# A change to a kernel

A Trainium2 kernel in raw Bass. Each change is traced through the code before it is run; then its result is given, and at the end why.

## The inputs

From the reference program:

~~~python
D_MODEL = 1024
BATCH = 1
SEQ = 512
DEPTH = 1
HEAD_DIM = 64
N_HEADS_SB = 8
N_HEADS_FOX = 8
D_SB = N_HEADS_SB * HEAD_DIM
D_FOX = N_HEADS_FOX * HEAD_DIM
D_FF = 2816
CONV_WIDTH = 3
Q_BLOCK = 128
LN_EPS = 1e-5
DEEPNORM_ALPHA = (2.0 * DEPTH) ** 0.25
DEEPNORM_BETA = (8.0 * DEPTH) ** -0.25
FORGET_BIAS_MEAN = 3.0
SPLIT_SIZES = (D_SB, D_SB, D_SB, D_FOX, D_FOX, D_FOX, N_HEADS_FOX, D_MODEL, D_MODEL)
SPLIT_POINTS = tuple(int(v) for v in np.cumsum(SPLIT_SIZES)[:-1])
N_IN = int(sum(SPLIT_SIZES))
kernel_name = 'hybrid_stickbreak_fox_convglu_deepnorm'
_drawn_inputs = setup_inputs
def setup_inputs(seed: int = 0) -> dict:
    key = jax.random.key(seed)
    ks = jax.random.split(key, 16)
    f32 = jnp.float32
    x = jax.random.normal(ks[0], (BATCH, SEQ, D_MODEL), f32)
    col_scale = np.ones((N_IN,), np.float32)
    bounds = (0,) + SPLIT_POINTS + (N_IN,)
    for idx in (2, 5):
        col_scale[bounds[idx]:bounds[idx + 1]] = DEEPNORM_BETA
    bias_offset = np.zeros((N_IN,), np.float32)
    bias_offset[bounds[6]:bounds[7]] = FORGET_BIAS_MEAN
    w_in = jax.random.normal(ks[1], (DEPTH, D_MODEL, N_IN), f32) * D_MODEL ** -0.5 * jnp.asarray(col_scale)
    b_in = 0.02 * jax.random.normal(ks[2], (DEPTH, N_IN), f32) + jnp.asarray(bias_offset)
    w_proj_sb = jax.random.normal(ks[3], (DEPTH, D_SB, D_MODEL), f32) * D_SB ** -0.5 * DEEPNORM_BETA
    w_proj_fox = jax.random.normal(ks[4], (DEPTH, D_FOX, D_MODEL), f32) * D_FOX ** -0.5 * DEEPNORM_BETA
    w_out = jax.random.normal(ks[5], (DEPTH, D_MODEL, D_MODEL), f32) * D_MODEL ** -0.5 * DEEPNORM_BETA
    ln1_g = 1.0 + 0.02 * jax.random.normal(ks[6], (DEPTH, D_MODEL), f32)
    ln1_b = 0.02 * jax.random.normal(ks[7], (DEPTH, D_MODEL), f32)
    w_up = jax.random.normal(ks[8], (DEPTH, D_MODEL, 2 * D_FF), f32) * D_MODEL ** -0.5
    w_conv = jax.random.normal(ks[9], (DEPTH, CONV_WIDTH, D_FF), f32) * CONV_WIDTH ** -0.5
    b_conv = 0.02 * jax.random.normal(ks[10], (DEPTH, D_FF), f32)
    w_down = jax.random.normal(ks[11], (DEPTH, D_FF, D_MODEL), f32) * D_FF ** -0.5 * DEEPNORM_BETA
    ln2_g = 1.0 + 0.02 * jax.random.normal(ks[12], (DEPTH, D_MODEL), f32)
    ln2_b = 0.02 * jax.random.normal(ks[13], (DEPTH, D_MODEL), f32)
    return {'x': x, 'w_in': w_in, 'b_in': b_in, 'w_proj_sb': w_proj_sb,
            'w_proj_fox': w_proj_fox, 'w_out': w_out, 'ln1_g': ln1_g, 'ln1_b': ln1_b,
            'w_up': w_up, 'w_conv': w_conv, 'b_conv': b_conv, 'w_down': w_down,
            'ln2_g': ln2_g, 'ln2_b': ln2_b}
def setup_inputs(seed=0):
    import zlib
    import numpy as np
    out = dict(_drawn_inputs(seed))
    spreads = {}
    factors = {'ln1_b': 2.741, 'b_conv': 8.0, 'ln2_g': 2.892, 'ln2_b': 2.747}
    for name, (base, spread) in spreads.items():
        noise = np.random.default_rng([zlib.crc32(name.encode()), seed]).standard_normal(out[name].shape)
        drawn = base * np.exp(spread * noise) if base else spread * noise
        out[name] = __import__('jax').numpy.asarray(drawn.astype(out[name].dtype))
    for name, factor in factors.items():
        out[name] = (out[name] * factor).astype(out[name].dtype)
    return out
~~~

## The kernel

This version passes the check below. Parts that the changes do not touch are left out, as marked.

~~~python
import concourse.bass as bass
from concourse import mybir
from contextlib import ExitStack
P = 128
D_MODEL = 1024
SEQ = 512
HEAD_DIM = 64
D_SB = 512
D_FOX = 512
N_FORGET = 8
D_FF = 2816
CONV_WIDTH = 3
LN_EPS = 1e-5
ALPHA = 2.0 ** 0.25
KB = D_MODEL // P
SB = SEQ // P
FB = D_FF // P
# ... lines 18 to 37 left out
FILLS = fills_of_halves()
# ... lines 39 to 49 left out
        last = fill_banks[-1][-1]
# ... lines 51 to 54 left out
FILL_BANKS, MIXED_BANKS = banks_of_halves()
QK_BLOCK = {(h // 2 + 1, index): FIRST[h] + k for h in range(HALVES) for k, (kind, index) in enumerate(FILLS[h])
            if kind == "qk"}
N_MERGE = FIRST[HALVES]
N_UP = N_MERGE + KB
N_DOWN = N_UP + 2 * FB
# ... lines 61 to 66 stand in the diff
COL_CW = COL_F + 1
COL_CB = COL_CW + CONV_WIDTH * FB
COL_SEL = COL_CB + FB
COL_MASK = COL_SEL + 6
N_COLS = COL_MASK + N_FORGET
KEY_OFF = [0, 640, 1024, 512]
QUERY_OFF = [896, 1024, 512, 0]
FLAT = 1280
MASKED = ([(768, 2)], [(384, 1), (1152, 1)])
def layer(nc, xT, x_tok, w_stream, w_out, cols, rows, square, out):
    f32, f32r, bf16 = mybir.dt.float32, mybir.dt.float32r, mybir.dt.bfloat16
    ACT, ALU, AX = mybir.ActivationFunctionType, mybir.AluOpType, mybir.AxisListType
    ds = bass.ds
    K = 1024
    area_w = (nc.sbuf_base + 63) // 64 * 64
    area_x, area_o, area_g = area_w + 32 * K, area_w + 64 * K, area_w + 96 * K
    area_a, area_c = area_w + 128 * K, area_w + 198 * K
    assert area_c + 5952 + 4 * K <= nc.sbuf_usable_end
    def at(name, shape, dt, offset):
        return nc.alloc_sbuf_tensor_at(name, shape, dt, offset=offset)
    w_raw = at("w_raw", [P, W_SLOTS, 1024], f32, area_w)
    w_lo = at("w_lo", [P, W_SLOTS, 1024], f32r, area_w)
    w_hi = at("w_hi", [P, W_SLOTS, 1024], f32r, area_w + 16 * K)
# ... lines 90 to 100 left out
    x1T_hi = at("x1T_hi", [P, KB, SEQ], f32r, area_o)
    x1T_lo = at("x1T_lo", [P, KB, SEQ], f32r, area_o + 16 * K)
# ... lines 103 to 132 left out
    o_sum = [at("sb_o_sum", [P, SEQ], f32, area_a + 64 * K), at("fx_o_sum", [P, SEQ], f32, area_a + 56 * K)]
    fx_p = at("fx_p", [P, FLAT], f32, area_a + 54 * K)
    fx_hi = at("fx_hi", [P, FLAT], f32r, area_a + 54 * K)
    fx_lo = at("fx_lo", [P, FLAT], f32r, area_a + 59 * K)
    vb_row = at("vb_row", [P, 1024], f32, area_a + 44 * K)
    sq_raw = at("sq_raw", [P, 3, P], f32, area_a + 54 * K)
    wout_hi = at("wout_hi", [P, KB, D_MODEL], f32r, area_a)
    wout_raw = at("wout_raw", [P, KB, D_MODEL], f32, area_a + 32 * K)
    wout_lo = at("wout_lo", [P, KB, D_MODEL], f32r, area_a + 32 * K)
    mg_t = at("mg_t", [P, 2, SEQ], f32, area_a + 64 * K)
    warm = at("warm", [P, SEQ], bf16, area_a)
# ... lines 144 to 149 stand in the diff
    ident_bf = at("ident_bf", [P, P], bf16, area_c + 2624 + 1536)
    mask_bf = at("mask_bf", [P, 2, P], bf16, area_c + 2624 + 1792)
    sb_mask = at("sb_mask", [P, 2, P], f32, area_c + 2624 + 512)
    fx_mask = at("fx_mask", [P, SEQ], f32, area_g + 26 * K)
    small = area_c + 2624 + 2816
    q_bias = at("q_bias", [P, 4 * PAIRS], f32, small)
# ... lines 156 to 167 left out
    def plain(ap):
        return ap.bitcast(f32)
    with ExitStack() as ctx:
        ps = ctx.enter_context(nc.psum_tensor("ps", [P, 8 * 512], f32))
        def bank(i):
            return ps[:, 512 * i:512 * (i + 1)]
        SB_PS, FX_PS = 0, 3 * 512
        def sem(name):
            return ctx.enter_context(nc.semaphore(name))
        raw_in = [sem(f"raw_in{i}") for i in range(W_SLOTS)]
# ... lines 178 to 186 left out
        hi_ready, lo_ready = sem("hi_ready"), sem("lo_ready")
        wout_hi_done, wout_split = sem("wout_hi_done"), sem("wout_split")
        block_done = sem("block_done")
# ... lines 190 to 214 left out
        mg_a, mg_b, mg_sum, mg_hi, merged = sem("mg_a"), sem("mg_b"), sem("mg_sum"), sem("mg_hi"), sem("merged")
        out_done = sem("out_done")
        ln_added, ln_stated, ln_aggred, ln_vared = sem("ln_added"), sem("ln_stated"), sem("ln_aggred"), sem("ln_vared")
        ln_logged, ln_rooted, ln_newton, ln_halved, ln_scale = (sem("ln_logged"), sem("ln_rooted"), sem("ln_newton"),
                                                                sem("ln_halved"), sem("ln_scale"))
        ln_gained, ln_done = sem("ln_gained"), sem("ln_done")
# ... lines 221 to 230 stand in the diff
        def other_rows(e):
            return rows_of(1 - e)
        def high_of(j, e):
            r = rows_of(e)
            return (sb_q, sb_k, fx_q)[j][e][r, :] if j < 3 else k_bias_rows[r, e, :]
        def f_columns(tile, half_):
# ... lines 237 to 242 stand in the diff
        def _(sp):
            def load(n, slot):
                sp.dma_start(w_raw[:, slot, :], w_stream[ds(n, 1), :, :].rearrange("o p c -> p (o c)")
                             if not isinstance(n, int) else w_stream[n, :, :]).then_inc(raw_in[slot], 16)
            def load_x(k):
                sp.dma_start(xT_raw[:, k, :], xT[k, :, :]).then_inc(x_in[k], 16)
            sp.dma_start(xT_raw[:, 0, :], xT[0, :, :]).then_inc(x_in[0], 16)
            sp.dma_start(w_raw[:, 0, 0:512], w_stream[0, :, 0:512]).then_inc(first_in, 16)
            sp.dma_start(w_raw[:, 0, 512:1024], w_stream[0, :, 512:1024]).then_inc(raw_in[0], 16)
# ... lines 252 to 256 left out
            sp.dma_start(col[:], cols).then_inc(const_in, 16)
            sp.dma_start(ident[:], square[:, 0, :]).then_inc(const_in, 16)
            sp.dma_start(sq_raw[:], square).then_inc(const_in, 16)
            sp.dma_start(vb_row[:], rows[0, :].partition_broadcast(P)).then_inc(vb_in, 16)
            def load_row(r):
                sp.dma_start(ln_rows[:, r, :], rows[1 + r, :].partition_broadcast(P)).then_inc(row_in[r], 16)
            def load_when_free(n):
                sp.wait_ge(block_done, n - (W_SLOTS - 1))
                load(n, n % W_SLOTS)
            def stack(b):
                for e in range(2):
                    own, other = rows_of(e), other_rows(e)
                    q, k = (sb_q[e], sb_k[e]) if b == 0 else (fx_q[e], fx_k[e])
                    k_other = k_lo[own, :] if b == 0 else k_bias_rows[own, e, :]
                    sp.dma_start(plain(q[other, :]), plain(q[own, :])).then_inc(stack_in[b], 16)
                    sp.dma_start(plain(k[other, :]), plain(k_other)).then_inc(stack_in[b], 16)
            for n in range(W_SLOTS, N_PAIR + 3):
                load_when_free(n)
                if n == N_PAIR + 2:
                    sp.wait_ge(qk_split, 2)
                    stack(0)
            for h in range(HALVES):
                pair = (h + 1) // 2
                for k in range(len(FILLS[h])):
                    load_when_free(FIRST[h] + 3 + k)
                    if h % 2 == 0 and k == 0:
                        sp.wait_ge(qk_split, pair * 4 + 4)
                        stack(1)
                    if h % 2 == 1 and h < TAIL and k == 2:
                        sp.wait_ge(qk_split, pair * 4 + 2)
                        stack(0)
            load_when_free(N_MERGE + 3)
            sp.wait_ge(fx_mixed, HALVES)
            for k in range(KB):
                if k == 3:
                    sp.wait_ge(o_split[0], HALVES)
                    sp.wait_ge(o_split[1], HALVES)
                sp.dma_start(wout_raw[:, k, :], w_out[P * k:P * (k + 1), :]).then_inc(wout_in[k], 16)
                if k % 2 == 1:
                    load_when_free(N_MERGE + 4 + k // 2)
            for s in range(SB):
                load_when_free(N_UP + s)
                sp.wait_ge(merged, FREE_MERGE + 2 * s + 2)
                sp.dma_start(x1[:, s, :], x_tok[P * s:P * (s + 1), :]).then_inc(tok_in[s], 16)
# ... lines 301 to 309 stand in the diff
            for r in range(2, 4):
                load_row(r)
            sp.wait_ge(block_done, N_DOWN)
            for k in range(RESIDENT):
                sp.dma_start(r_raw[:, k, :], w_stream[N_RESIDENT + k, :, :]).then_inc(last_in[k], 16)
            n_loop = (N_RESIDENT - N_DOWN - 4) // 4
            with sp.Fori(0, n_loop) as i:
                for j in range(4):
                    sp.wait_ge(block_done, 4 * i + (N_DOWN + 1 + j))
                    load(4 * i + (N_DOWN + 4 + j), (N_DOWN + j) % 4)
            for n in range(N_DOWN + 4 + 4 * n_loop, N_RESIDENT):
                load_when_free(n)
            for s in range(SB):
                for half_ in range(2):
                    cs = slice(512 * half_, 512 * (half_ + 1))
                    sp.wait_ge(ln_done, 2 * (SB + s) + half_ + 1)
                    sp.dma_start(out[P * s:P * (s + 1), cs], x1[:, s, cs]).then_inc(stored, 16)
            sp.wait_ge(stored, 16 * 2 * SB)
        @block.gpsimd
        def _(pool):
            def low(n, slot):
                pool.wait_ge(hi_ready, n + 1)
                for half_ in range(2):
                    cs = slice(512 * half_, 512 * (half_ + 1))
                    lo = nc.gpsimd.tensor_tensor(w_lo[:, slot, cs], w_raw[:, slot, cs], plain(w_hi[:, slot, cs]),
                                                 ALU.subtract)
                lo.then_inc(lo_ready, 1)
            def v_low(pair):
                for b in range(2):
                    pool.wait_ge(v_hi_done, pair * 2 + (b + 1))
                    nc.gpsimd.tensor_tensor(v_parts[:, b, :, :, 1, :], v_of_pair(pair, b),
                                            plain(v_parts[:, b, :, :, 0, :]), ALU.subtract).then_inc(v_split, 1)
# ... lines 342 to 346 left out
            pool.wait_ge(hi_ready, N_F + 1)
            nc.gpsimd.tensor_tensor(f_columns(w_hi, 1), f_columns(w_raw, 1), plain(f_columns(w_hi, 0)),
                                    ALU.subtract).then_inc(lo_ready, 1)
# ... lines 350 to 352 left out
            for h in range(HALVES):
                for n in range(FIRST[h] + 3, FIRST[h + 1] + 3):
                    if n <= N_MERGE:
                        low(n, n % 4)
                    if h % 2 == 0 and n == FIRST[h] + 3:
                        v_low(h // 2)
            low(N_MERGE + 1, (N_MERGE + 1) % 4)
            with pool.Fori(0, 2) as i:
                for j in range(4):
                    d = 4 * i + j
                    low(4 * i + (N_MERGE + 2 + j), (N_MERGE + 2 + j) % 4)
                    pool.wait_ge(wout_hi_done, d + 1)
                    row_block = (slice(None), ds(d, 1))
                    nc.gpsimd.tensor_tensor(wout_lo[row_block].rearrange("p o c -> p (o c)"),
# ... lines 367 to 377 stand in the diff
                nc.gpsimd.tensor_tensor(r_lo[:, k, :], r_raw[:, k, :], plain(r_hi[:, k, :]),
                                        ALU.subtract).then_inc(lo_ready, 1)
        @block.scalar
        def _(act):
            def table(index):
                act.add_instruction(mybir.InstLoadActFuncSet(
                    name=nc.get_next_instruction_name(), act_func_set_id=index,
                    engine=mybir.EngineType.Activation))
            def arrived(n, slot, turn):
                act.wait_ge(raw_in[slot], turn * 16 + 16)
            def high(n, slot, turn, used):
                arrived(n, slot, turn)
                if used is not None:
                    act.wait_ge(block_done, used)
                nc.scalar.activation(w_hi[:, slot, :], w_raw[:, slot, :], ACT.Copy).then_inc(hi_ready, 1)
            def high_in_order(n):
                high(n, n % 4, n // 4, n - 3 if n >= 4 else None)
            table(SET_LN_EXP)
            for k in range(KB):
                act.wait_ge(x_in[k], 16)
                nc.scalar.activation(xT_hi[:, k, :], xT_raw[:, k, :], ACT.Copy).then_inc(xhi_ready, 1)
# ... lines 399 to 402 left out
                nc.scalar.activation(w_hi[:, 0, 512:1024], w_raw[:, 0, 512:1024], ACT.Copy).then_inc(hi_ready, 1)
            arrived(N_F, N_F % 4, N_F // 4)
            act.wait_ge(block_done, N_F - 3)
            nc.scalar.activation(f_columns(w_hi, 0), f_columns(w_raw, 0), ACT.Copy).then_inc(hi_ready, 1)
# ... lines 407 to 418 left out
            def read_qk(pair, j, bank_, done, free):
# ... lines 420 to 422 left out
                biases, scale = (q_bias, HEAD_DIM ** -0.5) if j % 2 == 0 else (col, 1.0)
                read = nc.scalar.activation(qk_t[:, j % 2, :], bank(bank_), ACT.Identity,
                                            bias=biases[:, ds(pair * 4 + j, 1)], scale=scale)
                if pair == 0:
                    for e in range(2):
                        r = rows_of(e)
                        read = nc.scalar.activation(high_of(j, e), bank(bank_)[r, :], ACT.Identity,
                                                    bias=biases[r, ds(j, 1)], scale=scale)
# ... lines 431 to 437 left out
            def read_fill(h, k):
                kind, index = FILLS[h][k]
                if kind == "gate":
                    act.wait_ge(block_done, FIRST[h] + k + 1)
                    nc.scalar.activation(g_all[:, index, :], bank(FILL_BANKS[h][k]), ACT.Identity,
                                         bias=col[:, COL_G + index:COL_G + index + 1]).then_inc(block_read, 1)
# ... lines 444 to 450 left out
            def half(h):
# ... lines 452 to 468 left out
                for r in range(SB):
                    off, width = QUERY_OFF[r], P * (r + 1)
                    nc.scalar.activation(fx_p[:, off:off + width], fx_p[:, off:off + width], ACT.Exp,
                                         bias=fx_nmax[:, r:r + 1], scale=-1.0,
# ... lines 473 to 513 left out
            for d in range(KB):
# ... lines 515 to 519 left out
                nc.scalar.activation(wout_hi[:, d, :], wout_raw[:, d, :], ACT.Copy).then_inc(wout_hi_done, 1)
# ... lines 521 to 523 left out
            def root(k):
                act.wait_ge(ln_aggred, k + 1)
                nc.scalar.activation(ln_log[:], bn_mv[:, 1:2], ACT.Ln, bias=ln_eps[:]).then_inc(ln_logged, 1)
                act.wait_ge(ln_logged, k + 1)
                nc.scalar.activation(ln_r0[:], ln_log[:], ACT.Exp, scale=-0.5).then_inc(ln_rooted, 1)
            table(SET_LN_EXP)
            def x1_high(s):
                for half_ in range(2):
                    act.wait_ge(x1_turned, 2 * s + half_ + 1)
                    nc.scalar.activation(x1T_hi[:, 4 * half_:4 * half_ + 4, P * s:P * (s + 1)],
                                         bank(2 * s + half_).rearrange("p (k c) -> p k c", c=P),
                                         ACT.Copy).then_inc(x1_hi_done, 1)
# ... lines 536 to 538 left out
                root(s)
            x1_high(SB - 1)
            table(SET_GELU)
            def a_high(f, slot):
                act.wait_ge(act_ready, f + (FREE_ACT + 1))
                if not isinstance(f, int) or W_SLOTS <= f < FB - 1:
# ... lines 545 to 569 stand in the diff
                high_in_order(N_DOWN + f + 3)
            n_loop = (N_RESIDENT - N_DOWN - 5) // 4
            with act.Fori(0, n_loop) as i:
                for j in range(4):
                    a_high(4 * i + (j + 4), j)
                    m = N_DOWN + 2 + j + 3
                    high(None, m % 4, i + m // 4, 4 * i + (m - 3))
            assert N_DOWN + 4 * n_loop + 5 == N_RESIDENT
            for k in range(RESIDENT):
                act.wait_ge(last_in[k], 16)
                nc.scalar.activation(r_hi[:, k, :], r_raw[:, k, :], ACT.Copy).then_inc(hi_ready, 1)
# ... lines 581 to 585 left out
        def _(dve):
            def split_lo(out_lo, whole, part_hi):
                return nc.vector.tensor_tensor(out_lo, whole, plain(part_hi), ALU.subtract)
            nc.vector.memset(warm[:], 0.0).then_inc(warm_set, 1)
            dve.wait_ge(first_in, 16)
            nc.vector.tensor_copy(w_hi[:, 0, 0:512], w_raw[:, 0, 0:512]).then_inc(first_hi, 1)
            for k in range(KB):
                dve.wait_ge(xhi_ready, k + 1)
                split_lo(xT_lo[:, k, :], xT_raw[:, k, :], xT_hi[:, k, :]).then_inc(xlo_ready, 1)
# ... lines 595 to 623 left out
            nc.vector.tensor_tensor(f_log[:], f_min[:], f_e[:], ALU.subtract).then_inc(f_logged, 1)
            dve.wait_ge(f_logged, 1)
            nc.vector.tensor_tensor_scan(f_cum[:], f_log[:], f_zero[:], 0.0, ALU.add, ALU.add).then_inc(f_cumed, 1)
# ... lines 627 to 629 left out
            split_lo(f_lo[:], f_cum[:], f_hi[:]).then_inc(f_lo_done, 1)
            dve.wait_ge(f_lo_done, 1)
            def forget_rows(k, c0, sides):
                nc.vector.tensor_scalar(f_tmp[:], plain(f_lo[:]), col[:, c0 + 1:c0 + 2], col[:, c0 + 2:c0 + 3],
                                        ALU.mult, ALU.add).then_inc(f_part, 1)
                dve.wait_ge(f_part, k + 1)
                for side, r in sides:
                    nc.vector.scalar_tensor_tensor(side, plain(f_hi[r, :]), col[r, c0:c0 + 1], f_tmp[r, :],
                                                   ALU.mult, ALU.add).then_inc(f_ready, 1)
            def select_bias(h, e):
                other = other_rows(e)
                nc.vector.tensor_scalar(q_bias_rows[other, e, :], f_lhs[other, :], col[other, ds(COL_MASK + h, 1)],
                                        None, ALU.mult).then_inc(sel_ready, 1)
            def split_qk(j, m, read):
                dve.wait_ge(block_read, read)
                whole = qk_t[:, j % 2, :]
                halves = [(rows_of(e), e) for e in range(2)]
                hi = [high_of(j, e) for e in range(2)]
                if m >= 4:
                    for r, e in halves:
                        last = nc.vector.tensor_copy(hi[e], whole[r, :])
                    last.then_inc(qk_hi_done, 1)
                    dve.wait_ge(qk_hi_done, m - 3)
                for r, e in halves:
                    lo = (sb_ql[e][r, :], k_lo[r, :], q_bias_rows[r, e, :], fx_k[e][r, :])[j]
# ... lines 655 to 662 stand in the diff
            select_bias(0, 0)
            for j in range(2, 4):
                split_qk(j, j, j + 1)
            def split_next(h, j):
                pair = h // 2 + 1
                if h % 2 == 0 or pair == PAIRS:
# ... lines 669 to 684 left out
            def sb_sums(h, rs=range(SB)):
                dve.wait_ge(sb_relued, h + 1)
                dve.wait_ge(sb_lned, h + 1)
                for r in rs:
                    keys = slice(QUERY_OFF[r], QUERY_OFF[r] + P * (r + 1))
                    nc.vector.tensor_tensor_scan(sb_t[:, keys][:, ::-1], sb_t[:, keys][:, ::-1], sb_r[:, keys][:, ::-1],
                                                 0.0, ALU.add, ALU.add).then_inc(sb_summed, 1)
            def mask_sb(h):
                dve.wait_ge(sb_scored, h + 1)
                for first, step in ((768, 128), (384, 768)):
                    blocks = ps[:, SB_PS + first:SB_PS + first + 2 * step].rearrange("p (a c) -> p a c", a=2)[:, :, 0:P]
# ... lines 696 to 769 left out
            def ln_norm(s, k, gain):
# ... lines 771 to 776 left out
                nc.vector.scalar_tensor_tensor(x1[:, s, :], x1[:, s, :], bn_mv[:, 0:1], ln_rows[:, gain, :],
                                               ALU.subtract, ALU.mult).then_inc(ln_gained, 1)
                dve.wait_ge(ln_vared, k + 1)
                dve.wait_ge(ln_rooted, k + 1)
                nc.vector.scalar_tensor_tensor(ln_nt[:], ln_r0[:], ln_r0[:], ln_var[:], ALU.mult,
                                               ALU.mult).then_inc(ln_newton, 1)
                dve.wait_ge(ln_newton, k + 1)
                nc.vector.tensor_scalar(ln_nt[:], ln_nt[:], -0.5, 1.5, ALU.mult, ALU.add).then_inc(ln_halved, 1)
                dve.wait_ge(ln_halved, k + 1)
                nc.vector.tensor_tensor(ln_r[:], ln_nt[:], ln_r0[:], ALU.mult).then_inc(ln_scale, 1)
# ... lines 787 to 790 left out
                for half_ in range(2):
                    part = half_of(s, half_)
                    nc.vector.scalar_tensor_tensor(part, part, ln_r[:],
                                                   ln_rows[:, gain + 1, 512 * half_:512 * (half_ + 1)],
                                                   ALU.mult, ALU.add).then_inc(ln_done, 1)
            def x1_low(s):
                for half_ in range(2):
                    dve.wait_ge(x1_hi_done, 2 * s + half_ + 1)
                    where = (slice(None), slice(4 * half_, 4 * half_ + 4), slice(P * s, P * (s + 1)))
                    split_lo(x1T_lo[where], bank(2 * s + half_).rearrange("p (k c) -> p k c", c=P),
                             x1T_hi[where]).then_inc(x1_split, 1)
            for s in range(SB):
                dve.wait_ge(tok_in[s], 16)
                ln_add(s, s, 0, 2 * s)
                if s > 0:
                    x1_low(s - 1)
                ln_add(s, s, 1, 2 * s + 1)
                ln_norm(s, s, 0)
# ... lines 809 to 836 stand in the diff
                    a_low(4 * i + (j + 2), (j + 2) % 4)
            for f in range(2 + 4 * n_loop, FB):
                a_low(f, a_slot(f))
            for s in range(SB):
                for half_ in range(2):
                    ln_add(s, SB + s, half_, DOWN_BANKS[s][half_])
                ln_norm(s, SB + s, 2)
        @block.tensor
        def _(pe):
            def product(out_, lhs, rhs, start=False, stop=False):
                return nc.tensor.matmul(out_, lhs, rhs, start=start, stop=stop, skip_group_check=True)
            def split_product(out_, l_hi, l_lo, r_hi, r_lo, start, stop):
                product(out_, l_hi, r_hi, start=start)
                product(out_, l_hi, r_lo)
                return product(out_, l_lo, r_hi, stop=stop)
            def weight_ready(n):
                pe.wait_ge(lo_ready, n + 1)
            def column_block(n, slot, bank_, ks=range(KB)):
# ... lines 855 to 859 left out
                if KB - 1 in ks:
                    last.then_inc(block_done, 1)
# ... lines 862 to 907 left out
            def half(h):
# ... lines 909 to 925 left out
                def turned(base, weights):
                    for r in range(SB):
                        for c in range(r + 1):
                            o = base + KEY_OFF[c] + P * (r - c)
                            last = nc.tensor.transpose(
                                ps[:, o:o + P], weights[:, QUERY_OFF[r] + P * c:QUERY_OFF[r] + P * (c + 1)], ident[:])
                    return last
# ... lines 933 to 1003 left out
            def out_part(s, half_, ks):
                for k in ks:
# ... lines 1006 to 1008 left out
                    ms = (slice(None), k, slice(P * s, P * (s + 1)))
# ... lines 1010 to 1021 left out
            def up(n, slot, bank_, start, end):
                weight_ready(n)
                for k in range(KB):
                    w = (slice(None), slot, slice(P * k, P * (k + 1)))
                    last = split_product(bank(bank_)[:, start:end], w_hi[w], w_lo[w], x1T_hi[:, k, start:end],
                                         x1T_lo[:, k, start:end], k == 0 and start == 0, k == KB - 1)
                if end == SEQ:
                    last.then_inc(block_done, 1)
            most = SEQ // 2
            pe.wait_ge(x1_split, SB)
            up(N_UP, N_UP % 4, 0, 0, most)
            up(N_UP + 1, (N_UP + 1) % 4, 1, 0, most)
            turn(SB - 1)
            up(N_UP + 2, (N_UP + 2) % 4, 2, 0, most)
            pe.wait_ge(x1_split, 2 * SB)
# ... lines 1037 to 1048 stand in the diff
                return split_product(bank(DOWN_BANKS[s][half_]), a_hi[as_], a_lo[as_], w_part_hi[ws], w_part_lo[ws],
                                     isinstance(f, int) and f == 0, isinstance(f, int) and f == FB - 1)
            for tokens in ((0, 1), (2, 3)):
                for f in range(2):
                    pe.wait_ge(a_split, f + 1)
                    weight_ready(f + N_DOWN)
                    for s in tokens:
                        if s >= 2:
                            pe.wait_ge(act_ready, FREE_ACT + FB - 3 + s)
                        for half_ in range(2):
                            last = down(s, half_, f, f, w_hi, w_lo, (N_DOWN + f) % 4)
                    if s == SB - 1:
                        last.then_inc(block_done, 1)
            def down_block(f, place):
# ... lines 1063 to 1067 left out
                last.then_inc(block_done, 1)
            n_loop = (FB - RESIDENT - 2) // 4
# ... lines 1070 to 1139 left out
~~~

## The check

Each version is built for the chip and then run in the instruction-level simulator with its race detector on. The run must end, and the outputs must be finite and agree with the reference within bounds. A version can fail by a data race, a semaphore race, a deadlock, NaN or inf, wrong values, a read of memory that it has not written, or a refusal by the build. The simulator fills memory that was never written with NaN and refuses most reads of bytes that still belong to an earlier tile.

## Change 1, to the kernel above

~~~diff
--- before.py
+++ after.py
@@ -61,6 +61,9 @@
 N_BLOCKS = N_DOWN + FB
 W_SLOTS = 4
 RESIDENT = 5
+S_FROM, S_END = 2, FB // 2 - 1
+N_S = S_END - S_FROM
+T_ORDER = (1, 6, 3, 4, 7)
 COL_QK = 0
 COL_G = COL_QK + 4 * PAIRS
 COL_F = COL_G + NG
@@ -144,6 +147,18 @@
     aT = at("aT", [P, FB, SEQ], f32, area_a)
     conv = at("conv", [P, 2, SEQ], f32, area_a + 44 * K)
     gelu = at("gelu", [P, 2, SEQ], f32, area_a + 48 * K)
+    s_at = {2: area_x, 5: area_x + 8 * K, 1: area_x + 16 * K, 6: area_x + 24 * K, 7: area_g + 16 * K}
+    s_raw = {m: at(f"s_raw{m}", [P, KB // 2, SEQ // 2], f32, s_at[m]) for m in s_at}
+    s_lo = {m: at(f"s_lo{m}", [P, KB // 2, SEQ // 2], f32r, s_at[m]) for m in s_at}
+    s_hi = {m: at(f"s_hi{m}", [P, KB // 2, SEQ // 2], f32r, s_at[m] + 4 * K) for m in s_at}
+    t_raw = {m: at(f"t_raw{m}", [P, 512], f32, area_a + (52 + 2 * i) * K) for i, m in enumerate(T_ORDER)}
+    t_lo = {m: at(f"t_lo{m}", [P, 512], f32r, area_a + (52 + 2 * i) * K) for i, m in enumerate(T_ORDER)}
+    t_hi = {m: at(f"t_hi{m}", [P, 512], f32r, area_a + (62 + 2 * i) * K if i < 4 else area_c + 5952)
+            for i, m in enumerate(T_ORDER)}
+    m_two = at("m_two", [P, SEQ // 2], f32, area_c + 5952 + 2 * K)
+    m_less = at("m_less", [P, SEQ // 2], f32, area_c + 5952 + 2 * K)
+    m_sum = at("m_sum", [P, SEQ // 2], f32, area_c + 5952 + 3 * K)
+    m_more = at("m_more", [P, SEQ // 2], f32, area_c)
     f_lhs = at("f_lhs", [P, SEQ], f32, area_c)
     col = at("col", [P, N_COLS], f32, area_c + 2048)
     ident = at("ident", [P, P], f32, area_c + 2048 + 576)
@@ -221,10 +236,17 @@
         x1_turned, x1_hi_done, x1_split = sem("x1_turned"), sem("x1_hi_done"), sem("x1_split")
         cv_biased, cv_one, cv_done, gelu_done = sem("cv_biased"), sem("cv_one"), sem("cv_done"), sem("gelu_done")
         act_ready, a_hi_done, a_split = sem("act_ready"), sem("a_hi_done"), sem("a_split")
+        s_part, s_summed, s_hi_done, s_split = sem("s_part"), sem("s_summed"), sem("s_hi_done"), sem("s_split")
+        t_summed, t_hi_done, t_split = sem("t_summed"), sem("t_hi_done"), sem("t_split")
+        m1_done, m3_done, m7_done = sem("m1_done"), sem("m3_done"), sem("m7_done")
+        m2_copied, m25_added, m1_less = sem("m2_copied"), sem("m25_added"), sem("m1_less")
+        m3_more, up_done, m4_done, m4_less, gate_done = (sem("m3_more"), sem("up_done"), sem("m4_done"),
+                                                         sem("m4_less"), sem("gate_done"))
         STACK = 4 * 16
         N_RESIDENT = N_BLOCKS - RESIDENT
         FREE_MERGE = 4
         FREE_ACT = 2
+        S_ORDER = (2, 5, 1, 6, 7)
         block = ctx.enter_context(nc.Block())
         def rows_of(e):
             return slice(HEAD_DIM * e, HEAD_DIM * (e + 1))
@@ -237,6 +259,11 @@
             return tile[:, N_F % 4, :].rearrange("p (k c) -> p k c", c=P)[:, :, HEAD_DIM * half_:HEAD_DIM * (half_ + 1)]
         def v_of_pair(pair, b):
             return v_all[:, :, ds(pair * P + D_SB * b, P)].rearrange("p s (e d) -> p s e d", e=2)
+        HALF = SEQ // 2
+        GATE_SLOT, UP_SLOT = (N_UP + 2) % 4, (N_UP + 3) % 4
+        C11, C21, C12, C22 = (ps[:, 1024 + HALF * i:1024 + HALF * (i + 1)] for i in range(4))
+        def x_quarter(tile, keys, tokens):
+            return tile[:, 4 * keys:4 * keys + 4, HALF * tokens:HALF * (tokens + 1)]
         def a_slot(f):
             return f % W_SLOTS if f < FB - 1 else W_SLOTS
         @block.sync
@@ -301,9 +328,14 @@
                 if s < 2:
                     load_row(s)
             n_loop = (N_DOWN + 3 - N_UP - 4) // 4
-            with sp.Fori(0, n_loop) as i:
+            assert n_loop == S_END
+            for n in range(N_UP + 4, N_UP + 4 + 4 * S_FROM):
+                load_when_free(n)
+            with sp.Fori(S_FROM, S_END) as i:
                 for j in range(4):
                     sp.wait_ge(block_done, 4 * i + (N_UP + 1 + j))
+                    if j == 2:
+                        sp.wait_ge(t_summed, 5 * i + (5 - 5 * S_FROM))
                     load(4 * i + (N_UP + 4 + j), (N_UP + j) % 4)
             for n in range(N_UP + 4 + 4 * n_loop, N_DOWN + 4):
                 load_when_free(n)
@@ -367,11 +399,27 @@
                                             wout_raw[row_block].rearrange("p o c -> p (o c)"),
                                             plain(wout_hi[row_block].rearrange("p o c -> p (o c)")),
                                             ALU.subtract).then_inc(wout_split, 1)
-            n_loop = (N_RESIDENT - N_UP - 2) // 4
+            for n in range(N_UP + 2, N_UP + 4 * S_FROM + 2):
+                low(n, n % 4)
+            with pool.Fori(S_FROM, S_END) as i:
+                pool.wait_ge(hi_ready, 4 * i + (N_UP + 3))
+                nc.gpsimd.tensor_tensor(w_hi[:, GATE_SLOT, 512:1024], w_raw[:, GATE_SLOT, 0:512],
+                                        plain(w_hi[:, GATE_SLOT, 0:512]), ALU.subtract).then_inc(lo_ready, 1)
+                pool.wait_ge(hi_ready, 4 * i + (N_UP + 4))
+                nc.gpsimd.tensor_tensor(w_hi[:, UP_SLOT, 0:512], w_raw[:, UP_SLOT, 512:1024],
+                                        plain(w_hi[:, UP_SLOT, 512:1024]), ALU.subtract).then_inc(lo_ready, 1)
+                for j, m in enumerate(T_ORDER):
+                    pool.wait_ge(t_hi_done, 5 * i + (j + 1 - 5 * S_FROM))
+                    nc.gpsimd.tensor_tensor(t_lo[m][:], t_raw[m][:], plain(t_hi[m][:]),
+                                            ALU.subtract).then_inc(t_split, 1)
+                for j in range(4, 6):
+                    low(4 * i + (N_UP + j), (N_UP + j) % 4)
+            first = N_UP + 4 * S_END + 2
+            n_loop = (N_RESIDENT - first) // 4
             with pool.Fori(0, n_loop) as i:
                 for j in range(4):
-                    low(4 * i + (N_UP + 2 + j), (N_UP + 2 + j) % 4)
-            for n in range(N_UP + 2 + 4 * n_loop, N_RESIDENT):
+                    low(4 * i + (first + j), (first + j) % 4)
+            for n in range(first + 4 * n_loop, N_RESIDENT):
                 low(n, n % 4)
             for k in range(RESIDENT):
                 pool.wait_ge(hi_ready, N_RESIDENT + k + 1)
@@ -545,25 +593,63 @@
                     act.wait_ge(block_done, f + (N_DOWN - W_SLOTS + 1))
                 nc.scalar.activation(a_hi[:, slot, :], aT[:, ds(f, 1), :].rearrange("p o c -> p (o c)"),
                                      ACT.Copy).then_inc(a_hi_done, 1)
-            def up_pair(i):
-                for j in range(2):
-                    f = 2 * i + j
-                    for g in range(2):
-                        m = N_UP + 2 * j + g + 3
-                        high(None, m % 4, i + m // 4, 4 * i + (m - 3))
-                    act.wait_ge(block_done, 4 * i + (N_UP + 2 * j + 1))
-                    act.wait_ge(act_ready, f + 1)
-                    nc.scalar.activation(conv[:, j, :], bank(2 * j), ACT.Identity,
-                                         bias=col[:, ds(COL_CB + f, 1)],
-                                         scale=col[:, ds(f * CONV_WIDTH + (COL_CW + CONV_WIDTH - 1), 1)]
-                                         ).then_inc(cv_biased, 1)
-                    act.wait_ge(cv_done, f + 1)
-                    nc.scalar.activation(gelu[:, j, :], conv[:, j, :], ACT.Gelu).then_inc(gelu_done, 1)
-            with act.Fori(0, FB // 2 - 1) as i:
-                up_pair(i)
+            def gated_up(f, j, ready, count):
+                act.wait_ge(ready, count)
+                act.wait_ge(act_ready, f + 1)
+                nc.scalar.activation(conv[:, j, :], bank(2 * j), ACT.Identity,
+                                     bias=col[:, ds(COL_CB + f, 1)],
+                                     scale=col[:, ds(f * CONV_WIDTH + (COL_CW + CONV_WIDTH - 1), 1)]
+                                     ).then_inc(cv_biased, 1)
+                act.wait_ge(cv_done, f + 1)
+                nc.scalar.activation(gelu[:, j, :], conv[:, j, :], ACT.Gelu).then_inc(gelu_done, 1)
+            def plain_up(f):
+                gated_up(f, f % 2, block_done, N_UP + 2 * f + 1)
+            def sums_high(ms):
+                for m in ms:
+                    act.wait_ge(s_summed, S_ORDER.index(m) + 1)
+                    nc.scalar.activation(s_hi[m][:], s_raw[m][:], ACT.Copy).then_inc(s_hi_done, 1)
+            high_in_order(N_UP + 3)
+            high_in_order(N_UP + 4)
+            sums_high(S_ORDER[:3])
+            plain_up(0)
+            high_in_order(N_UP + 5)
+            if S_FROM > 1:
+                high_in_order(N_UP + 6)
+            sums_high(S_ORDER[3:])
+            plain_up(1)
+            for i in range(1, S_FROM):
+                for n in range(N_UP + 4 * i + 3, N_UP + 4 * i + 5):
+                    high_in_order(n)
+                plain_up(2 * i)
+                for n in range(N_UP + 4 * i + 5, N_UP + 4 * i + 6 + (i < S_FROM - 1)):
+                    high_in_order(n)
+                plain_up(2 * i + 1)
+            with act.Fori(S_FROM, S_END) as i:
+                for g, (slot, own) in enumerate(((GATE_SLOT, slice(0, 512)), (UP_SLOT, slice(512, 1024)))):
+                    n = N_UP + 2 + g
+                    arrived(None, slot, i + n // 4)
+                    act.wait_ge(block_done, 4 * i + (n - 3))
+                    nc.scalar.activation(w_hi[:, slot, own], w_raw[:, slot, own], ACT.Copy).then_inc(hi_ready, 1)
+                for j, m in enumerate(T_ORDER):
+                    act.wait_ge(t_summed, 5 * i + (j + 1 - 5 * S_FROM))
+                    nc.scalar.activation(t_hi[m][:], t_raw[m][:], ACT.Copy).then_inc(t_hi_done, 1)
+                gated_up(2 * i, 0, block_done, 4 * i + (N_UP + 1))
+                act.wait_ge(block_done, 4 * i + (N_UP + 3))
+                nc.scalar.activation(m_two[:], C21, ACT.Copy).then_inc(m2_copied, 1)
+                for j in range(4, 6):
+                    n = N_UP + j
+                    high(None, n % 4, i + n // 4, 4 * i + (n - 3))
+                gated_up(2 * i + 1, 1, gate_done, i + (1 - S_FROM))
+            high_in_order(N_DOWN - 2)
+            high_in_order(N_DOWN - 1)
+            act.wait_ge(m7_done, N_S)
             a_high(0, 0)
             a_high(1, 1)
-            up_pair(FB // 2 - 1)
+            high_in_order(N_DOWN)
+            plain_up(FB - 2)
+            high_in_order(N_DOWN + 1)
+            high_in_order(N_DOWN + 2)
+            plain_up(FB - 1)
             table(SET_LN_EXP)
             for f in range(2):
                 a_high(f + 2, f + 2)
@@ -655,8 +741,8 @@
                     last = split_lo(lo, whole[r, :], hi[e])
                 last.then_inc(qk_split, 1)
             split_qk(0, 0, 1)
+            split_qk(1, 1, 2)
             forget_rows(0, COL_SEL, [(k_bias_rows[other_rows(e), e, :], other_rows(e)) for e in range(2)])
-            split_qk(1, 1, 2)
             dve.wait_ge(f_ready, 2)
             forget_rows(1, COL_SEL + 3, [(f_lhs[:], slice(0, P))])
             dve.wait_ge(f_ready, 3)
@@ -809,28 +895,102 @@
             x1_low(SB - 1)
             dve.wait_ge(x1_split, 2 * SB - 2)
             dve.sem_inc(act_ready, FREE_ACT)
-            def up_pair(i):
-                for j in range(2):
-                    f = 2 * i + j
-                    for t, (before, after) in ((1, (cv_biased, cv_one)), (2, (cv_one, cv_done))):
-                        dve.wait_ge(before, f + 1)
-                        nc.vector.scalar_tensor_tensor(
-                            conv[:, j, t:SEQ], ps[:, 512 * 2 * j:512 * (2 * j + 1) - t],
-                            col[:, ds(f * CONV_WIDTH + (COL_CW + CONV_WIDTH - 1 - t), 1)], conv[:, j, t:SEQ],
-                            ALU.mult, ALU.add).then_inc(after, 1)
-                    dve.wait_ge(gelu_done, f + 1)
-                    dve.wait_ge(block_done, 4 * i + (N_UP + 2 * j + 2))
-                    nc.vector.tensor_tensor(aT[:, ds(f, 1), :].rearrange("p o c -> p (o c)"), bank(2 * j + 1),
-                                            gelu[:, j, :], ALU.mult).then_inc(act_ready, 1)
+            def taps(f, j):
+                for t, (before, after) in ((1, (cv_biased, cv_one)), (2, (cv_one, cv_done))):
+                    dve.wait_ge(before, f + 1)
+                    nc.vector.scalar_tensor_tensor(
+                        conv[:, j, t:SEQ], ps[:, 512 * 2 * j:512 * (2 * j + 1) - t],
+                        col[:, ds(f * CONV_WIDTH + (COL_CW + CONV_WIDTH - 1 - t), 1)], conv[:, j, t:SEQ],
+                        ALU.mult, ALU.add).then_inc(after, 1)
+            def times_up(f, j, ready, count):
+                dve.wait_ge(gelu_done, f + 1)
+                dve.wait_ge(ready, count)
+                nc.vector.tensor_tensor(aT[:, ds(f, 1), :].rearrange("p o c -> p (o c)"), bank(2 * j + 1),
+                                        gelu[:, j, :], ALU.mult).then_inc(act_ready, 1)
+            def plain_up(f):
+                taps(f, f % 2)
+                times_up(f, f % 2, block_done, N_UP + 2 * f + 2)
+            def blocks(ap):
+                return ap.rearrange("p k (s c) -> p k s c", c=P)
+            def turned(keys):
+                banks = ps[:, 4 * 512:8 * 512].rearrange("p (s b k c) -> p b k s c", s=2, b=2, c=P)
+                return banks[:, keys, :, :, :]
+            def x_sum(m):
+                hi = lambda keys, tokens=0: blocks(plain(x_quarter(x1T_hi, keys, tokens)))
+                lo = lambda keys, tokens=0: blocks(plain(x_quarter(x1T_lo, keys, tokens)))
+                whole = blocks(s_raw[m][:])
+                steps = {2: ((turned(0), hi(1, 1), ALU.add), (whole, lo(1, 1), ALU.add)),
+                         5: ((hi(0), hi(1), ALU.add), (whole, lo(0), ALU.add), (whole, lo(1), ALU.add)),
+                         1: ((turned(1), hi(0), ALU.add), (whole, lo(0), ALU.add)),
+                         6: ((turned(0), hi(0), ALU.subtract), (whole, lo(0), ALU.subtract)),
+                         7: ((hi(1), turned(1), ALU.subtract), (whole, lo(1), ALU.add))}
+                for i, (a, b, op) in enumerate(steps[m]):
+                    done = sum(len(steps[n]) - 1 for n in S_ORDER[:S_ORDER.index(m)]) + i
+                    if i > 0:
+                        dve.wait_ge(s_part, done)
+                    nc.vector.tensor_tensor(whole, a, b, op).then_inc(
+                        s_part if i < len(steps[m]) - 1 else s_summed, 1)
+            def x_sum_low(m):
+                dve.wait_ge(s_hi_done, S_ORDER.index(m) + 1)
+                split_lo(s_lo[m][:], s_raw[m][:], s_hi[m][:]).then_inc(s_split, 1)
+            def w_sums(i):
+                for slot in (GATE_SLOT, UP_SLOT):
+                    dve.wait_ge(raw_in[slot], 16 * i + (16 * ((N_UP + 2 + (slot == UP_SLOT)) // 4) + 16))
+                b11, b21 = (w_raw[:, GATE_SLOT, 512 * k:512 * (k + 1)] for k in range(2))
+                b12, b22 = (w_raw[:, UP_SLOT, 512 * k:512 * (k + 1)] for k in range(2))
+                for m, a, b, op in ((1, b11, b22, ALU.add), (6, b11, b12, ALU.add), (3, b12, b22, ALU.subtract),
+                                    (4, b21, b11, ALU.subtract), (7, b21, b22, ALU.add)):
+                    nc.vector.tensor_tensor(t_raw[m][:], a, b, op).then_inc(t_summed, 1)
+            def first_products(i, count):
+                dve.wait_ge(m2_copied, count)
+                dve.wait_ge(block_done, 4 * i + (N_UP + 4))
+                nc.vector.tensor_tensor(m_sum[:], C12, m_two[:], ALU.add).then_inc(m25_added, 1)
+            def other_products(count):
+                dve.wait_ge(m25_added, count)
+                dve.wait_ge(m1_done, count)
+                nc.vector.tensor_tensor(m_more[:], C11, m_sum[:], ALU.subtract).then_inc(m1_less, 1)
+                dve.wait_ge(m1_less, count)
+                dve.wait_ge(m3_done, count)
+                nc.vector.tensor_tensor(m_more[:], C12, m_more[:], ALU.add).then_inc(m3_more, 1)
+                dve.wait_ge(m3_more, count)
+                nc.vector.tensor_tensor(C22, C22, m_more[:], ALU.add).then_inc(up_done, 1)
+                dve.wait_ge(m4_done, count)
+                nc.vector.tensor_tensor(m_less[:], C21, m_sum[:], ALU.subtract).then_inc(m4_less, 1)
+                dve.wait_ge(m4_less, count)
+                dve.wait_ge(m7_done, count)
+                nc.vector.tensor_tensor(C11, C11, m_less[:], ALU.add).then_inc(gate_done, 1)
             def a_low(f, slot):
                 dve.wait_ge(a_hi_done, f + 1)
                 split_lo(a_lo[:, slot, :], aT[:, ds(f, 1), :].rearrange("p o c -> p (o c)"),
                          a_hi[:, slot, :]).then_inc(a_split, 1)
-            with dve.Fori(0, FB // 2 - 1) as i:
-                up_pair(i)
+            dve.wait_ge(x1_split, 2 * SB)
+            for m in S_ORDER[:3]:
+                x_sum(m)
+            taps(0, 0)
+            x_sum_low(S_ORDER[0])
+            times_up(0, 0, block_done, N_UP + 2)
+            for m in S_ORDER[1:3]:
+                x_sum_low(m)
+            for m in S_ORDER[3:]:
+                x_sum(m)
+            taps(1, 1)
+            x_sum_low(S_ORDER[3])
+            times_up(1, 1, block_done, N_UP + 4)
+            x_sum_low(S_ORDER[4])
+            for f in range(2, 2 * S_FROM):
+                plain_up(f)
+            with dve.Fori(S_FROM, S_END) as i:
+                w_sums(i)
+                taps(2 * i, 0)
+                first_products(i, i + (1 - S_FROM))
+                times_up(2 * i, 0, block_done, 4 * i + (N_UP + 2))
+                other_products(i + (1 - S_FROM))
+                taps(2 * i + 1, 1)
+                times_up(2 * i + 1, 1, up_done, i + (1 - S_FROM))
             a_low(0, 0)
             a_low(1, 1)
-            up_pair(FB // 2 - 1)
+            plain_up(FB - 2)
+            plain_up(FB - 1)
             n_loop = (FB - 3) // 4
             with dve.Fori(0, n_loop) as i:
                 for j in range(4):
@@ -1037,12 +1197,48 @@
             for n in range(N_UP, N_UP + 3):
                 up(n, n % 4, n - N_UP, most, SEQ)
             up(N_UP + 3, (N_UP + 3) % 4, 3, 0, SEQ)
-            with pe.Fori(1, FB // 2) as i:
-                for j in range(2):
-                    pe.wait_ge(act_ready, 2 * i + (j + 1))
-                    for g in range(2):
-                        m = 2 * j + g
-                        up(4 * i + (N_UP + m), (N_UP + m) % 4, m, 0, SEQ)
+            def plain_up(f, j):
+                pe.wait_ge(act_ready, f + 1)
+                for g in range(2):
+                    m = 2 * j + g
+                    up(2 * f + (N_UP + g), (N_UP + m) % 4, m, 0, SEQ)
+            def seven_products(i):
+                count = i + (1 - S_FROM)
+                def times(out_, w_high, w_low, x_high, x_low, start=False):
+                    for k in range(KB // 2):
+                        c = slice(P * k, P * (k + 1))
+                        last = split_product(out_, w_high[:, c], w_low[:, c], x_high[:, k, :], x_low[:, k, :],
+                                             start and k == 0, False)
+                    return last
+                def of_sums(m, out_):
+                    pe.wait_ge(t_split, 5 * i + (T_ORDER.index(m) + 1 - 5 * S_FROM))
+                    pe.wait_ge(s_split, S_ORDER.index(m) + 1)
+                    return times(out_, t_hi[m], t_lo[m], s_hi[m], s_lo[m])
+                def of_x(m, out_, keys, tokens):
+                    pe.wait_ge(t_split, 5 * i + (T_ORDER.index(m) + 1 - 5 * S_FROM))
+                    return times(out_, t_hi[m], t_lo[m], x_quarter(x1T_hi, keys, tokens), x_quarter(x1T_lo, keys, tokens))
+                pe.wait_ge(act_ready, 2 * i + 2)
+                weight_ready(4 * i + (N_UP + 2))
+                pe.wait_ge(s_split, 2)
+                times(C21, w_hi[:, GATE_SLOT, 0:512], w_hi[:, GATE_SLOT, 512:1024], s_hi[2], s_lo[2],
+                      start=True).then_inc(block_done, 1)
+                weight_ready(4 * i + (N_UP + 3))
+                times(C12, w_hi[:, UP_SLOT, 512:1024], w_hi[:, UP_SLOT, 0:512], s_hi[5], s_lo[5],
+                      start=True).then_inc(block_done, 1)
+                of_sums(1, C11).then_inc(m1_done, 1)
+                of_sums(6, C22)
+                pe.wait_ge(m25_added, count)
+                of_x(3, C12, 0, 0).then_inc(m3_done, 1)
+                of_x(4, C21, 1, 1).then_inc(m4_done, 1)
+                pe.wait_ge(m1_less, count)
+                of_sums(7, C11).then_inc(m7_done, 1)
+            for f in range(2, 2 * S_FROM):
+                plain_up(f, f % 2)
+            with pe.Fori(S_FROM, S_END) as i:
+                plain_up(2 * i, 0)
+                seven_products(i)
+            for f in range(FB - 2, FB):
+                plain_up(f, f % 2)
             def down(s, half_, f, slot_a, w_part_hi, w_part_lo, slot_w):
                 as_ = (slice(None), slot_a, slice(P * s, P * (s + 1)))
                 ws = (slice(None), slot_w, slice(512 * half_, 512 * (half_ + 1)))
~~~

### Trace

1. Hunks in order.
 - Constants: S_FROM=2, S_END=10, N_S=8, T_ORDER.
 - Tiles: s_* (8 KiB each, area_x and area_g+16K), t_* (area_a+52K to 70K, area_c+5952), m_two/m_less, m_sum, m_more.
 - Semaphores: s_*, t_*, m*, up_done, gate_done. Views C11, C21 in bank 2; C12, C22 in bank 3.
 - SP: two rounds of loads unrolled, then a loop 2..9 with a t_summed wait.
 - Pool: half-width lows in the loop, plus five t lows.
 - ACT: up_pair unrolled, sums_high, t highs, the m_two copy.
 - DVE: split_qk(1, 1, 2) moved ahead of forget_rows; x sums, w_sums, recombination.
 - PE: seven_products replaces the odd f of rounds 2..9.

2. Is the algebra right? `turned(keys)` views banks 4..7 as (s b k c). ACT's x1_high shows bank 2*s+half_ holding tokens of s and keys of half_, so turned(0)=A21 and turned(1)=A22 in full precision. The sums are S2=A21+A22, S5=A11+A12, S1=A11+A22, S6=A21-A11, S7=A12-A22. w_sums gives b11+b22, b11+b12, b12-b22, b21-b11, b21+b22. These are Strassen's factors. Recombining: C12=M5+M3; C21=M2+M4; C22=M6+(M1-(M2+M5)+(M3+M5))=M1-M2+M3+M6; C11=M1+M7+(M2+M4-(M2+M5)). All four are correct.

3. Written-bits. M2 starts with `start=True` on C21, clearing bank 2; M5 does so on C12, clearing bank 3. M1 into C11 and M6 into C22 follow in PE order without start. Their columns are clear, so the first matmul overwrites and the rest add. M3, M4, M7 add on set bits. The Trainium skill states that a DVE write leaves the bits alone; the next start clears them anyway. Values hold.

4. High counts. Before the hunk ACT has reached N_UP+2, since the old up_pair(0) began at N_UP+3. The new code issues +3, +4, +5, +6; i=1 issues +7, +8, then range(+9, +10), which is +9. Loop i=2 gives +10, +11, +12, +13; i=9 gives +38..+41; then N_DOWN-2 (+42), -1, N_DOWN, +1, +2. The later N_DOWN+f+3 continues without a gap.

5. Pool: range(N_UP+2, N_UP+10), then the loop from +10 to +41, then first=N_UP+42. lo_ready keeps one increment per block in order, so `weight_ready` means what it did.

6. SP: prelude loads +4..+11; i=2 loads +12..+15; i=9 ends at +43; the tail loads +44..+47. Is w_raw of the gate block overwritten before w_sums reads it? At j=2, i=2, SP waits for t_summed 5, and M2's block_done shows that Pool finished. j=3 follows on the same queue. Pool writes its lows into w_hi's unused half, so raw stays whole. Closed by `sp.wait_ge(t_summed, 5 * i + (5 - 5 * S_FROM))`.

7. raw_in in w_sums: 16*i+16*((N_UP+2)//4)+16 is the count ACT's turn i+n//4 gives. The next load of that slot waits on t_summed, so no later increment can meet the wait.

8. s_part: m=2 waits 1; m=5 waits 2, 3; m=1 waits 4; m=6 waits 5; m=7 waits 6. Parts increment in that order. s_hi_done and s_split run 2, 5, 1, 6, 7 on ACT and DVE alike.

9. Deadlock at the start: DVE x_sum 2, 5, 1, then taps(0). ACT does +3, +4 (block_done N_UP+1, given by PE's second half of N_UP), sums_high of three, conv(0). DVE needs s_hi 2, already issued. ACT's sums_high of 6 and 7 wait on DVE after times_up(0), which needs gelu(0), earlier on ACT. No cycle.

10. Loop trip i=5: PE plain_up(10) waits act_ready 11; seven_products waits 12, so f=9 is done. ACT: +22 and +23 high, five t highs, gated_up(10), then M2's block_done N_UP+23, m_two. DVE: w_sums, taps(10), first_products, times_up(10), other_products. PE's M3 needs m25_added, its M7 needs m1_less; both come from DVE steps needing only M2, M5, M1. ACT's gated_up(11) waits gate_done 4. Nothing waits backward.

11. Reuse between trips: t_raw is rewritten by w_sums(i+1), after DVE waited m7_done, the last PE read. m_two at i+1 waits M2(i+1), which needs act_ready of f=2i+1, after m_less was consumed. The end: `act.wait_ge(m7_done, N_S)` is 8 before a_high(0, 0), so reuse of area_x by a_hi is covered.

12. New tiles against old bytes: aT ends at area_a+44K, conv at 48K, gelu at 52K, t_raw at 62K, t_hi at 70K, the start of area_c. t_hi[7] to area_c+8000, m_two to 9024, m_sum to 10048, equal to the asserted end. m_more covers dead f_lhs bytes. What else lives in area_x and area_g+16K is in omitted lines; x1_split 8 puts the sums behind out_part and the first LN.

13. Operand rules: x_sum takes one PSUM input and at most three free dims; m_sum takes C12 plus SBUF; Pool touches SBUF only. The moved split_qk keeps qk_split order and waits block_read 2; ACT's reader lines are partly omitted.

14. Banks: M1 writes C11 in bank 2 with no wait on m2_copied, while ACT may read C21. M6 does likewise in bank 3 beside the m_sum read. `m4_less` reads C21 right as M7 writes C11. The columns are disjoint, and every same-column pair is ordered (m25_added before M3, M2's block_done before the copy, m1_less before M7). The Trainium skill warns that two engines in one bank and quadrant at once raise an error on the chip, disjoint columns included. So this is a genuine hazard. By elements touched there is no unordered pair; by whole banks there is one, nearly certain at m4_less/M7.

15. Weighing: counts, values, reuse and progress all close. The riskiest access is m4_less on C21 beside M7 on C11. `pe.wait_ge(m1_less, count)` orders C11 itself but not the bank. If the race check counts columns, the version passes; if it counts whole banks, the failure is a race there. With every column access ordered, a pass is the narrow expectation.

Verdict before the run: it passes the check (chance of passing: 60 in 100).

### Result

The version failed with a data race.

~~~text
PsumBankConflict: PSUM bank conflict (core 0): Activation READ(ps) and the earlier PE WRITE(ps) both use PSUM bank 2, partitions 0-31, and nothing orders them: the earlier instruction is PE instruction #2162 and engine Activation is only synchronized with PE instructions through #2143.
Prior Instruction I-5300 :  PE Matmult out=[dt.float32@ps_set+1024:[[4096, 128], [1, 256]]] in=[dt.float32r@s_hi1_128_set+512:[[1024, 128], [1, 256]], dt.float32r@t_hi1_141_set+256:[[512, 128], [1, 128]]] start_tensor_calc=False stop_tensor_calc=False tile_size=(128, 128) tile_position=(0, 0) 
Current Instruction I-1534 : ACT Activation wait:S[block_done]>=R[Activation_tmp_1531] out=[dt.float32@m_two_146_set:[[256, 128], [1, 256]]] in=[dt.float32@ps_set+1280:[[4096, 128], [1, 256]], 0, 1, 0] func=ActivationFunctionType.Copy  update:S[m2_copied]++1
~~~

## Trying a fix

Step 14 found it. I-5300 is M1 writing C11 at 1024; I-1534 copies C21 at 1280, both in bank 2, with `m2_copied` unawaited. M6, M4 and M7 lack the same bank-wide order. PE must wait for `m2_copied`, `m25_added`, `m1_less` and `m4_less` in turn.

~~~diff
--- before.py
+++ after.py
@@ -1226,10 +1226,12 @@
                 times(C12, w_hi[:, UP_SLOT, 512:1024], w_hi[:, UP_SLOT, 0:512], s_hi[5], s_lo[5],
                       start=True).then_inc(block_done, 1)
+                pe.wait_ge(m2_copied, count)
                 of_sums(1, C11).then_inc(m1_done, 1)
+                pe.wait_ge(m25_added, count)
                 of_sums(6, C22)
-                pe.wait_ge(m25_added, count)
                 of_x(3, C12, 0, 0).then_inc(m3_done, 1)
+                pe.wait_ge(m1_less, count)
                 of_x(4, C21, 1, 1).then_inc(m4_done, 1)
-                pe.wait_ge(m1_less, count)
+                pe.wait_ge(m4_less, count)
                 of_sums(7, C11).then_inc(m7_done, 1)
             for f in range(2, 2 * S_FROM):
~~~

Each read of banks 2 and 3 by ACT or DVE now ends before PE's next write there. The new risk is a deadlock, but the copy needs only M2, `m25_added` needs M5, `m1_less` needs M1, and `m4_less` needs M3 and M4, all issued before the matching wait. All four counts rise by one per trip. A second fault hidden by the early stop, likely in tile reuse over left-out lines, remains the main doubt. Chance of passing: 85 in 100.

The patched version passed the check.

The run confirms that PE's four waits satisfy the race detector, including the pairs beside M6, M4 and M7 that the first report had not reached; the patched version was not run on a chip. The patch cures the fault and keeps all seven products. It gives up the overlap of M1, M6, M4 and M7 with the ACT or DVE read of the same bank. No wait was tested alone. Another place to mend is the line that packs the four views into two banks, but `gated_up` and `taps` read across both halves of bank 2 and `times_up` across both halves of bank 3, and all three would have to change if each view got a bank of its own.

## Why change 1 failed

The rule that decides is the detector's: between two different engines, a PSUM access counts by bank and partition quadrant, not by column. `C11` and `C21` are the two halves of bank 2. Before the change each product had a whole bank, and PE rewrote it only after an `act_ready` wait that followed its readers.

A run on a chip would be harmed when the two overlap: the Trainium skill's PSUM page reports an error and wrong reads for a TensorE write beside a ScalarE read, disjoint columns included.

The trace in hindsight. Step 14 held the fault and the rule that condemns it. Step 15 then allowed that the checker might count columns and forecast a pass, though the rule just cited counts whole banks.

Step 14 also says "by whole banks there is one, nearly certain at m4_less/M7". There were four: the two that it names beside M1 and M6, that one, and the `m1_less` read of `C11` while M4 writes `C21`, which it missed, since before M4 PE had waited only for `m25_added` among the counts of these reads. The ACT copy beside M1 comes earliest and was reported.

Step 10's "Nothing waits backward" is sound for progress but says nothing of banks. The patched version gives each of the four reads a wait on PE before the next write to its bank.

To carry over. When a change packs two PSUM results into separate columns of one bank, order every two accesses to that bank by different engines that share a partition quadrant, disjoint columns included.
